# A change to a kernel

A Trainium2 kernel in raw Bass. Each change is traced through the code before it is run; then its result is given, and at the end why.

## The inputs

From the reference program:

~~~python
D_MODEL = 1024
BATCH = 1
SEQ = 256
DEPTH = 1
CHUNK = 64
Q_BLOCK = 128
HEAD_DIM = 64
N_HEADS_SB = 8
N_HEADS_FOX = 8
D_SB = N_HEADS_SB * HEAD_DIM
D_FOX = N_HEADS_FOX * HEAD_DIM
N_BRANCH = 2
IN_SIZES = (D_SB, D_SB, D_SB, D_SB,
            D_FOX, D_FOX, D_FOX, D_FOX,
            N_HEADS_FOX,
            N_BRANCH * D_MODEL)
D_IN = sum(IN_SIZES)
EPS = 1e-6
NEG_BIG = -1e30
D_MIX = D_MODEL
D_ATTN = D_MIX // 2
D_CONV = D_MIX - D_ATTN
N_HEADS = D_ATTN // HEAD_DIM
N_KV = 2
HPG = N_HEADS // N_KV
KV_DIM = N_KV * HEAD_DIM
N_MIX_GROUPS = D_MIX // HEAD_DIM
CONV_WIDTH = 3
CMP_LEN = 32
CMP_STRIDE = 16
CMP_HIDDEN = 256
SLC_LEN = 64
N_SELECT = 16
WINDOW = 512
N_BUCKETS = 32
MAX_DISTANCE = 128
N_GROUPS = 8
EXPERTS_PER_GROUP = 8
N_EXPERTS = N_GROUPS * EXPERTS_PER_GROUP
TOP_K = 2
D_EXPERT = D_MODEL // 2
MOE_BLOCK = 128
FORCED_SCORE = 1e4
N_IN = D_ATTN + 6 * KV_DIM + 3 * N_HEADS + 3 * D_CONV
_drawn_inputs = setup_inputs
def setup_inputs(seed=0):
    out = dict(first_inputs(seed))
    for name, value in second_inputs(seed + 1).items():
        if name != "x":
            out[name + "_2"] = value
    return out
def setup_inputs(seed=0):
    import zlib
    import numpy as np
    out = dict(_drawn_inputs(seed))
    spreads = {}
    factors = {'b_ada': 2.997,
     'norm_g': 5.418,
     'b_gate': 8.0,
     'b_ada_2': 3.965,
     'norm1_w_2': 5.784,
     'q_norm_w_2': 8.0,
     'k_norm_w_2': 8.0,
     'cmp_pos_k_2': 8.0,
     'cmp_pos_v_2': 3.098,
     'out_norm_w_2': 7.397,
     'norm2_w_2': 7.453,
     'b_group_2': 8.0,
     'b_expert_2': 8.0}
    for name, (base, spread) in spreads.items():
        noise = np.random.default_rng([zlib.crc32(name.encode()), seed]).standard_normal(out[name].shape)
        drawn = base * np.exp(spread * noise) if base else spread * noise
        out[name] = jnp.asarray(drawn.astype(out[name].dtype))
    for name, factor in factors.items():
        out[name] = (out[name] * factor).astype(out[name].dtype)
    return out
~~~

## The kernel

This version passes the check below. Parts that the changes do not touch are left out, as marked.

~~~python
from contextlib import ExitStack
import numpy as np
import concourse.bass as bass
from concourse import mybir
ALU = mybir.AluOpType
ACT = mybir.ActivationFunctionType
F32 = mybir.dt.float32
I32 = mybir.dt.int32
AX = mybir.AxisListType.X
P = 128
T = 256
TI = T // P
D = 1024
DC = D // P
HD = 64
H = 8
W5 = 512
EPS = 1e-6
NEG = -1e30
QSCALE = HD ** -0.5
NCMP = (T - 32) // 16 + 1
# ... lines 22 to 25 left out
ROUNDS = MAIN + 2 * T // SLOTS // ITEMS
# ... lines 27 to 29 left out
BROWS = 16
HTV_LAST = 4
FIRST_BANKS = (0, 1, 2, 5)
GROUPS = 3
AHEAD = 2
PAIRS, ALL_PAIRS = MAIN // 2, ROUNDS // 2
C_ID, C_INV, C_GE, C_LE, C_LT, C_ONE, C_GT, C_IOTA, C_S1, C_S1C, C_S2, C_S2C = [k * P for k in range(12)]
C_NM = 12 * P
C_NS = C_NM + 256
C_D64 = C_NS + P
C_D8 = C_D64 + 64
C_THR = C_D8 + 8
C_N = C_THR + 8
def constants():
    p = np.arange(P)[:, None]
    f = np.arange(P)[None, :]
    blocks = [p == f, (p + f >= 0) / 32.0, p >= f, p <= f, p < f, p >= 0 * f, p > f, f + 0 * p,
              f == p + 1, (p == 127) & (f == 0), f == p + 2, f == p - 126]
    f2 = np.arange(256)[None, :]
    blocks.append(np.where(128 + p - f2 >= 0, 0.0, NEG))
    blocks.append(np.where(p >= f, NEG, 0.0))
    blocks.append(np.tile(64.0 - np.arange(64), (P, 1)))
    blocks.append(np.tile(8.0 - np.arange(8), (P, 1)))
    blocks.append(np.tile(np.append(32.0 * np.arange(1, 8), 1e9), (P, 1)))
    return np.concatenate([np.asarray(b, np.float32) for b in blocks], 1)
def bucket_onehot():
    dist = 255 - np.arange(BM)
    n = np.maximum(dist, 0)
    nf = np.maximum(n, 1).astype(np.float32)
    large = 16 + (np.log(nf / np.float32(16)) / np.float32(np.log(8.0)) * np.float32(16)).astype(np.int32)
    b = np.where(n < 16, n, np.minimum(large, 31))
    b = np.where(dist < 0, 32, b)
    return (np.arange(33)[:, None] == b[None, :]).astype(np.float32)
def build(nc, t, out):
    with ExitStack() as ctx:
        def sb(name, cols, dt=F32, parts=P):
            return ctx.enter_context(nc.sbuf_tensor(name, [parts, cols], dt))
        def sem(name):
            return ctx.enter_context(nc.semaphore(name))
# ... lines 69 to 75 stand in the diff
        x = sb("x_sb", TI * D)
        flex = sb("flex", 4096)
        hT, zS, PT = flex[:, 0:DC * T], flex[:, 2048:2816], flex[:, 2816:3584]
        hoT_all = sb("hoT", BM)
        hoT = hoT_all[0:33, :]
# ... lines 81 to 86 left out
        Pb = sb("Pb", 2 * 384)
        R = sb("R", 384)
        U = sb("U", 2 * 384)
# ... lines 90 to 101 left out
        fl = sb("fl", 6 * 16)
# ... lines 103 to 114 left out
        def cc(o, n=P, parts=P):
            return cst[0:parts, o:o + n]
        IDN = cc(C_ID)
        def ar(o, n):
            return arena[:, o:o + n]
        qT = [ar(0, 1024), ar(2048, 1024)]
        kT = [ar(1024, 1024), ar(3072, 1024)]
        vv = [ar(4096, 1024), ar(5120, 1024)]
# ... lines 123 to 130 stand in the diff
        qkT = ar(6272, 1536)
        kvd = ar(7808, 1024)
        vS = ar(8832, 512)
        X = ar(9344, 1024)
        Hh = ar(10368, 512)
        HE = ar(10880, 512)
        HTk = ar(11392, 64)
        HTv = ar(11456, 512)
        kc = ar(11968, 128)
        kcT = ar(16000, 32)
        Vbd = ar(12112, 512)
        Pc = ar(12624, 512)
        PcT = ar(13136, 512)
        bgt = ar(13648, 1024)
        cu = ar(14672, 1024)
        bR = arena[0:8, 15360:15360 + BM]
        Sc = ar(15696, 256)
        G3 = ar(15952, 48)
        cw0 = ar(4736, 1024)
        cw1 = ar(7808, 1024)
        cw2 = ar(9344, 1024)
        sq = hT
        xe = ar(0, 1024)
        hE = ar(1024, 512)
        hA = ar(1536, 512)
        actT = ar(2048, 512)
        ye = ar(2560, 1024)
        sel, wsel, wc = (U[:, k * 256:(k + 1) * 256] for k in range(3))
        rL = Pb[:, 0:144]
        rE, rO1, rO2, rA = (Pb[:, 144 + k * P:144 + (k + 1) * P] for k in range(4))
        cmpi = Pb[:, 656:736]
# ... lines 162 to 167 left out
        def mslot(q):
# ... lines 169 to 174 left out
            return arena[:, (8192, 12288, 4096)[q - 2]:(8192, 12288, 4096)[q - 2] + 4096]
        def ahead_of(j, e, n):
            homes = [grow[:, 0:W5], grow[:, W5:D], ar(3584, W5), hoT_all[:, 0:W5], cst[:, C_S1:C_S1 + W5], wr[:, 0:W5]]
            homes += [spare[:, k * W5:(k + 1) * W5] for k in range(6)]
            homes += [grow[:, D:D + W5], grow[:, D + W5:2 * D], wrs[:, 0:W5], mod2p[:]]
            return homes[8 * j + 2 * e + n]
# ... lines 181 to 188 stand in the diff
        top_in = [sem(f"top_in{q}") for q in range(2)]
        h0_a, h0_v = sem("h0_a"), sem("h0_v")
        ring_in = [sem(f"ring_in{s}") for s in range(RING)]
        mring_in = [sem(f"mring_in{s}") for s in range(2 * ITEMS)]
        mring_free = sem("mring_free")
        first_in = [sem(f"first_in{j}") for j in range(3)]
        last_in = [sem(f"last_in{j}") for j in range(3)]
        second_free, third_in = sem("second_free"), sem("third_in")
        first_free, t_y, t_ye = sem("first_free"), sem("t_y"), sem("t_ye")
        (ld_id, ld_cst, ld_x, ld_rowsA, ld_rowsB, ld_rows1, ld_small, ld_grow, ld_pool, st_pool, st_out) = [
            sem(n) for n in ("ld_id", "ld_cst", "ld_x", "ld_rowsA", "ld_rowsB", "ld_rows1", "ld_small", "ld_grow",
                             "ld_pool", "st_pool", "st_out")]
        (ms_done, xn_done, xt_done, hta_done, htv_done, ab_done, mod_raw, cols_tr, c1_ok, colB_ok,
         c2_e, c2_ok, ab_ok, ab2_ok) = [
            sem(n) for n in ("ms_done", "xn_done", "xt_done", "hta_done", "htv_done", "ab_done",
                             "mod_raw", "cols_tr", "c1_ok", "colB_ok", "c2_e", "c2_ok", "ab_ok", "ab2_ok")]
        unit_done = [sem("unit_done0"), sem("unit_done1")]
        unit_free = [sem("unit_free0"), sem("unit_free1")]
        (misc_done, misc_free, mod_ok, mod2_sum, tr_done, tr_free, e_sig) = [
            sem(n) for n in ("misc_done", "misc_free", "mod_ok", "mod2_sum", "tr_done", "tr_free", "e_sig")]
        (st_half, st_z, st_zc, st_ln, st_L, st_Lm, st_c, st_w, st_pv) = [
            sem(n) for n in ("st_half", "st_z", "st_zc", "st_ln", "st_L", "st_Lm", "st_c", "st_w", "st_pv")]
        (fx_u, fx_z, fx_m, fx_p, fx_r, fx_fs, fx_sc, fx_pv) = [
            sem(n) for n in ("fx_u", "fx_z", "fx_m", "fx_p", "fx_r", "fx_fs", "fx_sc", "fx_pv")]
        names = ("f_e f_l f_lf ya_ok mg_ok x_ok sq_ok qk_ok cp_T cp_X cp_h cp_e cp_H cp_w2 cp_v cp_k cp_z cp_s "
                 "cp_x cp_p cp_n cv_w cv_w2 rb_ok pad_ok att_ok ld_bg bg_ok").split()
        (f_e, f_l, f_lf, ya_ok, mg_ok, x_ok, sq_ok, qk_ok, cp_T, cp_X, cp_h, cp_e, cp_H, cp_w2, cp_v, cp_k, cp_z,
         cp_s, cp_x, cp_p, cp_n, cv_w, cv_w2, rb_ok, pad_ok, att_ok, ld_bg, bg_ok) = [sem(n) for n in names]
# ... lines 217 to 222 stand in the diff
            sem(n) for n in ("m_sel", "m_wsel", "m_d", "m_xe", "m_e", "m_a", "m_at", "m_atc", "m_ye", "m_cb", "m_cbf",
                             "m_wt", "m_wc", "m_ch")]
        dve_ch, act_ch = sem("dve_chain"), sem("act_chain")
        def colchunk(w, c0, n=W5):
            return w[:, c0:c0 + n].rearrange("(c p) n -> p c n", p=P), (DC, n)
        w_in, w_in2 = t["w_in"][0], t["w_in_2"][0]
        ada, ada2 = t["w_ada"][0], t["w_ada_2"][0]
        ada_home = [ar(8192 * (1 - h), 8192).rearrange("p (c s n) -> p c s n", c=DC, s=2) for h in range(2)]
# ... lines 231 to 238 left out
        for w in (t["w_o_sb"][0], t["w_o_fox"][0]):
            chunks.append((w.rearrange("(c p) n -> p c n", p=P), (4, 1024)))
# ... lines 241 to 245 left out
        for w in (t["cmp_k_w1_2"][0], t["cmp_v_w1_2"][0]):
            chunks.append((w.rearrange("(j p) n -> p j n", p=P), (16, 256)))
# ... lines 248 to 258 left out
            a, b = chunks[n][1]
            return ringv(n)[:, 0:a * b].rearrange("p (a b) -> p a b", a=a)
        def unit_read(u):
            return unit_done[u % 2], u // 2 + 1
# ... lines 263 to 269 stand in the diff
        def rows(ap, c0, n):
            return bass.AP(tensor=ap.tensor, offset=ap.offset + c0, ap=[[0, P], [1, n]])
        def early(tile):
            return tile.rearrange("p (b n) -> p b n", b=2)[:, :, 0:256]
        def late(tile):
            return tile.rearrange("p (b n) -> p b n", b=2)[:, :, 256:384]
        Z_early = ps[:, 2, :].rearrange("p (b n) -> p b n", b=2)
        Z_late = ps[:, 3, 0:256].rearrange("p (b n) -> p b n", b=2)
        def diag(tile):
            return bass.AP(tensor=tile.tensor, offset=tile.offset, ap=[tile.ap[0], [256, 2], [1, P]])
# ... lines 280 to 309 left out
        def zb(buf, b):
            return buf[:, b * 384:(b + 1) * 384]
# ... lines 312 to 315 left out
        JA, JB = PT[:, 0:W5], Pb[:, 0:W5]
        block = ctx.enter_context(nc.Block())
        @block.sync
        def _(sp):
            sp.dma_start(cst[:, 0:2 * P], t["constants"][:, 0:2 * P]).then_inc(ld_id, 16)
# ... lines 321 to 329 left out
            for n in [mod2(0), proj(2), mod2(1)] + list(range(RING + 1, NCH)):
                if n >= RING:
                    sp.wait_ge(*read_by[n - RING])
                sp.dma_start(cview(n), chunks[n][0]).then_inc(ring_in[n % RING], 16)
            w1, w3, w2 = t["w1_2"][0], t["w3_2"][0], t["w2_2"][0]
            def load(half, g, e, expert):
                slots, _ = group_of(half, g)
                q = slots[e]
                w = (w1, w3, w2)[g][bass.ds(expert, 1)] if not isinstance(expert, int) else (w1, w3, w2)[g][expert:expert + 1]
# ... lines 339 to 351 left out
            first = [[read_by[NCH - 4]], [read_by[NCH - 3]], out_of_arena, [], [],
                     [read_by[NCH - 2]], [read_by[NCH - 1]], [(r_lg, 2)]]
            for g in range(2):
                for e in range(ITEMS):
# ... lines 356 to 358 left out
                    if g == 1 and e == 0:
                        sp.wait_ge(st_pool, ST_WR)
# ... lines 361 to 397 left out
            with sp.If(n_over > 0):
                with sp.Fori(PAIRS, ALL_PAIRS) as k:
                    pair(k, [sp.value_load(ids[0:1, bass.ds((k - PAIRS) * (2 * ITEMS) + e, 1)], min_val=0, max_val=NE - 1)
# ... lines 401 to 412 left out
        def _(pe):
            used = [0]
            units = [0]
            misc = [0]
# ... lines 417 to 425 left out
            def misc_bank():
                if misc[0]:
                    pe.wait_ge(misc_free, misc[0])
                misc[0] += 1
# ... lines 430 to 433 left out
            def mod_product(n, bank, done):
                chunk_in(n)
                for c in range(DC):
                    j = c % 4
                    mm = pe.matmul(ps[32 * j:32 * j + 32, bank, :], c32[:, c * 32:(c + 1) * 32], cview(n)[:, c, :],
                                   start=c < 4, stop=c >= 4, skip_group_check=True)
                mm.then_inc(done, 1)
            def keep_clock(n, bank):
                for _ in range(n):
                    pe.matmul(ps[:, bank, 0:256], IDN, cst[:, 0:256], start=True, stop=True)
            def to_features(src3, i, k):
                pe.wait_ge(xn_done, k)
                for c in range(DC):
                    mm = pe.transpose(ps[:, (2, 5)[i] + c // 4, (c % 4) * P:(c % 4 + 1) * P],
                                      src3[:, i, c * P:(c + 1) * P], IDN)
# ... lines 449 to 451 left out
            pe.transpose(ps[:, 7, 0:40], rowsA[0:40, :], cst[0:40, C_ID:C_ID + 40]).then_inc(cols_tr, 1)
            pe.wait_ge(c1_ok, 1)
            def first_modulation(h, k):
                pe.wait_ge(ada_in[h][k], 16)
                for c in (2 * k, 2 * k + 1):
                    for j in range(4):
                        mm = pe.matmul(ps[32 * j:32 * j + 32, 4, 0:256], c32[:, c * 32:(c + 1) * 32],
                                       ada_home[h][:, c, j // 2, (j % 2) * 256:(j % 2 + 1) * 256],
                                       start=c == 0, stop=c == DC - 1, skip_group_check=True)
                if k == 3:
                    mm.then_inc(mod_raw, 1)
            def first_columns(h):
                pe.wait_ge(mod_ok, h + 1)
                for m in range(2):
                    mm = pe.matmul(ps[:, 4, m:8:2], modt[:, m * P:(m + 1) * P], cst[:, C_ID:C_ID + P:32],
                                   start=True, stop=True, skip_group_check=True)
# ... lines 468 to 474 left out
            def first_unit(u, h, between=None):
# ... lines 476 to 481 left out
                for m2 in range(2):
# ... lines 483 to 485 left out
                    for c in range(4 * h, 4 * h + 4):
                        if u == 0 and m2 == 0:
                            first_ready(c)
                        mm = pe.matmul(ps[:, FIRST_BANKS[u], m2 * 256:(m2 + 1) * 256], cview(n)[:, c, o:o + P],
                                       hT3[:, c, :], start=c == 0 and m2 == 0, stop=c == DC - 1, skip_group_check=True)
# ... lines 491 to 508 left out
            pe.transpose(ps[:, 7, 0:116], rowsB[0:116, :], cst[0:116, C_ID:C_ID + 116]).then_inc(cols_tr, 1)
            def stationary_unit(n, half, between=None, moving=hT3, kc_=DC):
                b = unit_bank()
                for m2 in range(2):
                    if between is not None and m2 == 1:
                        between()
                    for c in range(kc_):
                        mm = pe.matmul(ps[:, b, m2 * 256:(m2 + 1) * 256],
                                       cview(n)[:, c, (2 * half + m2) * P:(2 * half + m2 + 1) * P],
                                       moving[:, c, :], start=c == 0, stop=c == kc_ - 1, skip_group_check=True)
                mm.then_inc(unit_done[b], 1)
            def token_unit(lhs3, i, rhs, kc_, n=W5, between=None):
                b = unit_bank()
                for c in range(kc_):
                    if between is not None and c == kc_ // 2:
                        between()
                    mm = pe.matmul(ps[:, b, 0:n], lhs3[:, c, i * P:(i + 1) * P], rhs[:, c, :],
                                   start=c == 0, stop=c == kc_ - 1, skip_group_check=True)
                mm.then_inc(unit_done[b], 1)
            def f_logits(i):
                if i == 0:
                    misc_bank()
                for c in range(DC):
                    mm = pe.matmul(ps[:, 7, i * 8:(i + 1) * 8], hT3[:, c, i * P:(i + 1) * P],
# ... lines 533 to 547 stand in the diff
                pe.wait_ge(mod2_sum, q + 1)
                if q in (4, 5):
                    mm = pe.matmul(ps[:, 7, :], cc(C_ONE), part[:], start=True, stop=True)
                elif 6 <= q < 10:
                    lo = 64 * (q % 2)
                    for c in range(DC):
                        mm = pe.matmul(ps[lo:lo + 64, 7, c:c + 1], part[:, c::DC], cst[:, C_ONE:C_ONE + 1],
                                       start=True, stop=True)
                else:
                    for m in range(4):
                        mm = pe.matmul(ps[:, 7, m:m + 1], part[:, m * P:(m + 1) * P], cst[:, C_ONE:C_ONE + 1],
                                       start=True, stop=True)
                mm.then_inc(misc_done, 1)
            def stick_scores(m):
                if m == 0:
                    pe.wait_ge(ld_cst, 16)
                    pe.wait_ge(unit_free[0], 2)
                    pe.wait_ge(unit_free[1], 2)
                else:
                    pe.wait_ge(st_w, m)
                kw = dict(stop=False, skip_group_check=True)
                for first in range(2):
# ... lines 570 to 572 left out
                    mm = pe.matmul(Z_early[:, b0, :], k0[:, 0:P], q0, start=first == 0, **kw)
                    mm2 = pe.matmul(Z_late[:, b1, :], k1[:, P:T], q1[:, P:T], start=first == 0, **kw)
                    if first == 0:
                        mm.then_inc(st_half, 1)
                        mm2.then_inc(st_half, 1)
                        pe.wait_ge(st_half, 2 * m + 2)
                mm.then_inc(st_z, 1)
                mm2.then_inc(st_z, 1)
# ... lines 581 to 593 stand in the diff
                pe.matmul(ps[:, 6, h * HD:(h + 1) * HD], w[:, blocks[1]:blocks[1] + P], v0, start=start0,
                          stop=False, skip_group_check=True)
                return pe.matmul(ps[:, 6, h * HD:(h + 1) * HD], w[:, blocks[2]:blocks[2] + P], v1, start=False,
                                 stop=False, skip_group_check=True)
            def pair_pv(w, v, m, start):
                o = (m % 2) * 256
                for j in range(2):
                    for b in range(2):
                        h = 2 * m + b
                        mm = pe.matmul(ps[64 * b:64 * b + 64, 5 + m // 2, o + j * P:o + 256], v[:, j, h * HD:(h + 1) * HD],
                                       w[:, b * 384 + j * 256:b * 384 + 256 + j * P], start=start and j == 0, stop=j == 1,
                                       skip_group_check=True)
                return mm
            def stick_pv(m):
                if m == 0:
                    pe.wait_ge(unit_free[0], 3)
                    pe.wait_ge(unit_free[1], 3)
                pe.wait_ge(st_w, m + 1)
                pair_pv(Pb, v3[0], m, m % 2 == 0).then_inc(st_pv, 1)
            def fox_scores(m):
                if m == 0:
                    pe.wait_ge(unit_free[0], 6)
                    pe.wait_ge(unit_free[1], 6)
                    pe.wait_ge(st_w, 4)
                else:
                    pe.wait_ge(fx_m, 2 * m)
                kw = dict(skip_group_check=True)
                kq = [(kT3[1][64 * b:64 * b + 64, m, :], qT3[1][64 * b:64 * b + 64, m, :]) for b in range(2)]
# ... lines 622 to 628 stand in the diff
                for c in range(3):
                    mm = pe.transpose(ps[:, 4, c * P:(c + 1) * P], zb(Pb, b)[:, c * P:(c + 1) * P], IDN)
                mm.then_inc(tr_done, 1)
            def fox_pv(m):
                if m == 0:
# ... lines 634 to 637 left out
                pair_pv(PT, v3[1], m, m % 2 == 0).then_inc(fx_pv, 1)
# ... lines 639 to 649 left out
            for u in range(3, 26):
# ... lines 651 to 660 left out
                    if q not in (2, 6):
                        stationary_unit(n, half, between)
                    else:
                        token_unit(hT3, half, cview(n), DC, between=between)
                if u == 3:
# ... lines 666 to 673 stand in the diff
                    fox_pv(u // 2 - 8)
                if u in (14, 16, 18, 20):
                    fox_scores(u // 2 - 7)
                if u in (15, 17, 19, 21):
                    fox_transposes(u - 15)
            def gate_row(k):
                misc_bank()
                if k % 2 == 0:
                    mod_product(ADAG + k // 2, 7, misc_done)
                else:
                    pe.matmul(ps[:, 7, :], cc(C_INV), modt[:], start=True, stop=True).then_inc(misc_done, 1)
            def rel_bias(n0, n1):
                misc_bank()
                pe.matmul(ps[0:8, 7, 0:n1 - n0], rbx[0:33, :], hoT[0:33, n0:n1], start=True,
                          stop=True).then_inc(misc_done, 1)
# ... lines 689 to 719 left out
            def qk_transposes(i):
                pe.wait_ge(qk_ok, i + 1)
                for blocks in (range(4), range(4, 6)):
                    tr_bank()
                    for c in blocks:
                        mm = pe.transpose(ps[:, 4, (c % 4) * P:(c % 4 + 1) * P],
                                          QK4[:, i, 2 * c:2 * c + 2, :].rearrange("p h d -> p (h d)"), IDN)
# ... lines 727 to 737 left out
            for kv in range(2):
                for g in range(2):
                    for i in range(TI):
                        mm = pe.transpose(ps[:, 2 + kv, g * 256 + i * P:g * 256 + (i + 1) * P],
                                          kvd6[:, i, kv, g, :, :].rearrange("p a d -> p (a d)"), IDN)
# ... lines 743 to 751 left out
            def attn_scores(w):
                m, a = w // 2, w % 2
                if w:
                    pe.wait_ge(fx_m, 8 + 2 * w)
                qk = [(qkT3[64 * g:64 * g + 64, m, :], qkT3[64 * g:64 * g + 64, 4 + a, :]) for g in range(2)]
                for g, (q, k) in enumerate(qk):
                    pe.matmul(ps[:, 2 + g, 0:P], q[:, 0:P], k[:, 0:P], start=True, stop=False, skip_group_check=True)
                for g, (q, k) in enumerate(qk):
                    pe.matmul(ps[:, 2 + g, P:384], q[:, P:T], k[:, 0:T], start=False, stop=True,
                              skip_group_check=True).then_inc(fx_z, 1)
            attn_tr = {}
            def attn_pv(w, g):
                m, a = w // 2, w % 2
                pe.wait_ge(tr_free, attn_tr[2 * w + g] + 1)
                pv(zb(PT, g), vS4[:, a, 0, g * HD:(g + 1) * HD], vS4[:, a, 1, g * HD:(g + 1) * HD], 4 * g + m,
# ... lines 767 to 770 left out
            def features_shift():
                pe.wait_ge(misc_free, misc[0])
                pe.wait_ge(wsh_ok, 1)
                for c in range(DC):
                    mm = pe.matmul(ps[:, 7, 144:216], cc(C_ONE), wrs[:, c * 72:(c + 1) * 72], start=c == 0,
# ... lines 776 to 779 left out
            for w in range(10):
                if w == 1:
                    pe.wait_ge(cp_X, 4)
                    pe.wait_ge(misc_free, misc[0])
# ... lines 784 to 788 left out
                if w == 7:
                    pe.wait_ge(cv_w, 4)
                    for i in range(TI):
                        b = unit_bank()
                        terms = [(C_S1, 1, i), (C_S2, 0, i)] + ([(C_S1C, 1, 0), (C_S2C, 0, 0)] if i else [])
                        for k, (o, wi, i2) in enumerate(terms):
                            mm = pe.matmul(ps[:, b, :], cc(o), cwp[wi][:, i2, :], start=k == 0,
# ... lines 796 to 826 left out
                if w == 4:
                    pe.wait_ge(cp_k, 1)
                    tr_bank()
                    pe.transpose(ps[:, 4, 0:16], kc[0:16, :], cst[0:16, C_ID:C_ID + 16]).then_inc(tr_done, 1)
                    k_tr = trs[0]
                if w == 5:
                    pe.wait_ge(misc_free, misc[0])
# ... lines 834 to 868 left out
            for n in range(2):
                chunk_in(WO2 + n)
                for c in range(4, DC):
                    pe.matmul(ps[:, banks[n], :], hT3[:, c, 0:P], cview(WO2 + n)[:, c, :], start=c == 4, stop=False,
                              skip_group_check=True)
# ... lines 874 to 877 left out
            for n in range(2):
                for c in range(4):
                    mm = pe.matmul(ps[:, banks[n], :], hT3[:, c, 0:P], cview(WO2 + n)[:, c, :], start=False, stop=c == 3,
                                   skip_group_check=True)
# ... lines 882 to 901 left out
            for c in range(DC):
                if c == 4:
                    pe.wait_ge(ld_pool, LD_WR)
# ... lines 905 to 928 left out
            pe.matmul(ps[:, 7, RK + 64:RK + P], cc(C_LT), A3[:, 1, :], start=False, stop=True).then_inc(r_rk, 1)
# ... lines 930 to 944 left out
            def round_(k, half, first=False, last=False, second=False):
# ... lines 946 to 955 left out
                for g in range(2):
# ... lines 957 to 968 left out
                    for c in range(DC):
# ... lines 970 to 975 left out
                        for e in range(ITEMS):
                            mm = pe.matmul(ps[32 * e:32 * e + 32, g, :], xe3[:, c, 32 * e:32 * e + 32],
                                           mslot(slots[e])[:, c * W5:(c + 1) * W5], start=c == 0, stop=c == DC - 1,
                                           skip_group_check=True)
# ... lines 980 to 984 left out
                for j in range(4):
                    mm = pe.transpose(ps[:, 6, j * P:(j + 1) * P], hA[:, j::4], IDN)
# ... lines 987 to 992 left out
                for j in range(4):
                    if first and j < AHEAD:
                        pe.wait_ge(first_in[j], 16 * 2 * ITEMS)
                    elif j < 3 and (first or last):
                        pe.wait_ge((first_in if first else last_in)[j], 16 * ITEMS)
                    elif j == 3 or j == 0:
                        for q in slots:
                            pe.wait_ge(mring_in[q], landed(k, fill))
                    for n in range(2):
                        for e in range(ITEMS):
                            o = (j - AHEAD if first else j) * D + n * W5
                            w = ahead_of(j, e, n) if first and j < AHEAD else mslot(slots[e])[:, o:o + W5]
                            mm = pe.matmul(ps[32 * e:32 * e + 32, 2 + n, :], actT3[:, j, 32 * e:32 * e + 32], w,
                                           start=j == 0, stop=j == 3, skip_group_check=True)
# ... lines 1007 to 1040 left out
        def _(act):
# ... lines 1042 to 1053 left out
            def to_hT(a, i, k, bank=(2, 5)):
                act.wait_ge(xt_done, k)
                for c in range(4):
# ... lines 1057 to 1059 left out
                    elif a[1] is None:
# ... lines 1061 to 1077 left out
            act.activation(colB[:, 120:128], colB[:, 0:8], ACT.Exp, scale=-1.0).then_inc(c2_e, 1)
            def unit_wait(u):
                act.wait_ge(unit_done[u % 2], u // 2 + 1)
            def unit_copy(u):
# ... lines 1082 to 1086 left out
                elif q in (1, 5):
# ... lines 1088 to 1096 left out
                squares(JA, x3[:, i, n * W5:(n + 1) * W5], D, ssum[:, o:o + 1])
                squares(JB, xn3[:, i, n * W5:(n + 1) * W5], D, ssum[:, o + 1:o + 2])
            def stick_soft(m):
                act.wait_ge(st_zc, m + 1)
# ... lines 1101 to 1111 stand in the diff
                    act.wait_ge(tr_done, pt_done)
                z, p = zb(zS, b), zb(Pb, b)
                act.activation(p[:, 0:P], z[:, 0:P], ACT.Exp, bias=MX[:, 16 + 2 * b:17 + 2 * b],
                               accum_out=SM[:, sm(k):sm(k) + 1])
                act.activation(p[:, P:384], z[:, P:384], ACT.Exp, bias=MX[:, 17 + 2 * b:18 + 2 * b],
# ... lines 1117 to 1120 left out
            def p_copy(b, pv_need):
# ... lines 1122 to 1124 left out
                act.copy(zb(PT, b), ps[:, 4, 0:384]).then_inc(tr_free, 1)
                trs[0] += 1
            def soft_scale(k):
                act.wait_ge(fx_r, k + 1)
                p = zb(Pb, k % 2)
# ... lines 1130 to 1132 left out
            for u in range(26):
# ... lines 1134 to 1138 left out
                if u < 24:
# ... lines 1140 to 1142 left out
                    elif q in (3, 7):
                        unit_wait(u)
                        act.activation(sz3[q // 4][:, u % 2, :], ps[:, u % 2, :], ACT.Exp, scale=-1.0).then_inc(e_sig, 1)
                    else:
# ... lines 1147 to 1149 left out
                        for m2 in range(2):
                            c = 2 * (u - 16) + m2
                            ins = act.activation(gate(u - 16)[:, m2 * 256:(m2 + 1) * 256],
                                                 ps[:, u % 2, m2 * 256:(m2 + 1) * 256], ACT.Exp, scale=-1.0,
                                                 bias=bgn[:, c:c + 1])
                        ins.then_inc(unit_free[u % 2], 1)
                if u == 3:
                    act.wait_ge(f_e, 1)
                    link(act.activation(fl[:, 32:48], fl[:, 32:48], ACT.Exp))
                    act.activation(fl[:, 32:48], fl[:, 32:48], ACT.Ln, bias=1.0).then_inc(f_l, 1)
# ... lines 1160 to 1177 left out
            for i in range(TI):
                for k in range(3):
# ... lines 1180 to 1192 left out
                    elif k == 1:
                        act.copy(vS4[:, 1, i, :], src[:, 128:256])
                        act.copy(QK4[:, i, 10:12, :], src[:, 0:128].rearrange("p (h d) -> p h d", h=2))
                        act.activation(G3[:, i * 24:(i + 1) * 24], src[:, 256:280], ACT.Exp, scale=-1.0) \
# ... lines 1197 to 1230 left out
            for w in range(10):
# ... lines 1232 to 1243 left out
                if w == 1:
                    act.wait_ge(cp_h, 1)
                    act.activation(HE[0:64, 0:256], ps[0:64, 7, 0:256], ACT.Exp, scale=-1.0).then_inc(cp_e, 1)
# ... lines 1247 to 1265 left out
                if w == 5:
                    act.wait_ge(cp_s, 1)
                    act.activation(Pc4[:, :, :, 0:16], Sc4, ACT.Exp).then_inc(cp_x, 1)
# ... lines 1269 to 1296 left out
            for i in range(TI):
                for n in range(2):
                    act.wait_ge(x_ok, 4 + 2 * i + n + 1)
                    act.wait_ge(ms_done, n_ms[0])
                    squares(U[:, 0:W5], x3[:, i, n * W5:(n + 1) * W5], D, ssum[:, 12 + 2 * i + n:13 + 2 * i + n])
                    if i == n == 1:
                        x_columns(1, 1, 2)
                    elif i == 1:
# ... lines 1305 to 1307 left out
                    elif n == 1:
                        x_columns(0, 0)
            normed(1)
            for i in range(TI):
                act.wait_ge(r_s, i + 1)
                act.activation(rG[:, 8 * i:8 * i + 8], rG[:, 8 * i:8 * i + 8], ACT.Exp)
                act.activation(rt[:, 8 + i:9 + i], rt[:, 6 + i:7 + i], ACT.Exp).then_inc(r_e, 1)
            def round_(it):
# ... lines 1316 to 1322 left out
                act.activation(hE, ps[:, 0, :], ACT.Exp, scale=-1.0).then_inc(m_e, 1)
# ... lines 1324 to 1333 left out
        def _(dve):
# ... lines 1335 to 1339 left out
            def bc(ap, n):
                return bass.AP(tensor=ap.tensor, offset=ap.offset, ap=list(ap.ap) + [[0, n]])
# ... lines 1342 to 1355 left out
            def to_hT(a, i, k, bank=(3, 6)):
                dve.wait_ge(xt_done, k)
                for c in range(4, DC):
# ... lines 1359 to 1361 left out
                    elif a[1] is None:
# ... lines 1363 to 1373 left out
            def first_features(h):
# ... lines 1375 to 1384 left out
                for c in range(o, o + 4):
                    dve.tensor_scalar(hT3[:, c, P:T], ps[:, 5 + h, (c % 4) * P:(c % 4 + 1) * P], ab[:, c:c + 1],
# ... lines 1387 to 1403 left out
            def stick_split(m):
# ... lines 1405 to 1407 left out
                dve.tensor_scalar(early(zS), Z_early, 40.0, None, ALU.min)
                dve.tensor_scalar(late(zS), Z_late, 40.0, None, ALU.min).then_inc(st_zc, 1)
                dve.tensor_scalar(early(U[:]), Z_early, 40.0, -40.0, ALU.max, ALU.add)
                link(dve.tensor_scalar(late(U[:]), Z_late, 40.0, -40.0, ALU.max, ALU.add))
            def stick_log(m):
                dve.wait_ge(st_ln, m + 1)
# ... lines 1414 to 1419 stand in the diff
                    dve.wait_ge(fx_p, k - 1)
                z = zb(zS, b)
                dve.tensor_tensor_reduce(z[:, 0:P], ps[:, 2 + b, 0:P], bias0, 1.0, -3e38, ALU.add, ALU.max,
                                         MX[:, 2 * b:2 * b + 1])
                link(dve.tensor_tensor_reduce(z[:, P:384], ps[:, 2 + b, P:384], bias1, 1.0, -3e38, ALU.add, ALU.max,
                                              MX[:, 2 * b + 1:2 * b + 2]))
                dve.tensor_scalar(MX[:, 16 + 2 * b:18 + 2 * b], MX[:, 2 * b:2 * b + 2], -1.0, None, ALU.mult) \
                    .then_inc(fx_m, 1)
            def gate_raw():
                dve.wait_ge(misc_done, misc[0] + 1)
                dve.tensor_copy(modt[:], ps[:, 7, :]).then_inc(misc_free, 1)
                misc[0] += 1
            def mod_row(o):
                dve.wait_ge(misc_done, misc[0] + 1)
                dve.tensor_tensor(grow[:, o:o + W5], grow[:, o:o + W5], ps[:, 7, :], ALU.add).then_inc(misc_free, 1)
                misc[0] += 1
# ... lines 1436 to 1451 left out
            misc = [0]
            dve.wait_ge(c2_ok, 1)
            for u in range(26):
                q = u // 2
                if u == 3:
                    dve.wait_ge(misc_done, 1)
                    dve.wait_ge(ld_small, 16 * 11)
                    f2 = fl[:, 0:16].rearrange("p (i h) -> p i h", i=2)
                    b2 = bass.AP(tensor=bfr[:].tensor, offset=bfr[:].offset, ap=[bfr[:].ap[0], [0, 2], [1, 8]])
                    dve.tensor_tensor(f2, ps[:, 7, 0:16].rearrange("p (i h) -> p i h", i=2), b2,
                                      ALU.add).then_inc(misc_free, 1)
                    misc[0] += 1
                    dve.wait_ge(misc_free, 1)
                    link(dve.tensor_scalar(fl[:, 16:32], fl[:, 0:16], -1.0, None, ALU.mult))
                    dve.tensor_tensor(fl[:, 32:48], fl[:, 0:16], fl[:, 16:32], ALU.min).then_inc(f_e, 1)
                    dve.wait_ge(f_l, 1)
                    dve.scalar_tensor_tensor(fl[:, 48:64], fl[:, 16:32], 0.0, fl[:, 32:48], ALU.max,
                                             ALU.add).then_inc(f_lf, 1)
# ... lines 1470 to 1472 left out
                if u % 2 == 1 and 5 <= u < 5 + 2 * MODQ:
# ... lines 1474 to 1478 left out
                    elif k >= 6:
                        lo, o = 64 * (k % 2), DC * ((k - 6) // 2)
                        dve.wait_ge(misc_done, misc[0] + 1)
                        dve.tensor_tensor(mod2c[lo:lo + 64, 24 + o:32 + o], ps[lo:lo + 64, 7, 0:DC],
                                          pcol[lo:lo + 64, o:o + DC], ALU.add).then_inc(misc_free, 1)
                        misc[0] += 1
                    else:
                        dve.wait_ge(misc_done, misc[0] + 1)
# ... lines 1487 to 1502 stand in the diff
                        dve.reciprocal(CO[:, 2 * k:2 * k + 2], SM[:, 2 * k:2 * k + 2]).then_inc(fx_r, 1)
                if u in (6, 7, 14, 15):
                    s = sz3[q // 4][:, u % 2, :]
                    dve.wait_ge(e_sig, (u - 5) if u < 8 else (u - 11))
# ... lines 1507 to 1534 left out
            for b in range(2):
                for j in range(4):
# ... lines 1537 to 1543 left out
                    if u in (28, 29):
                        lo, n_ = (0, W5) if u == 28 else (W5, BM - W5)
                        dve.wait_ge(misc_done, misc[0] + 1)
                        dve.tensor_copy(bR[:, lo:lo + n_], ps[0:8, 7, 0:n_]).then_inc(misc_free, 1)
                        misc[0] += 1
# ... lines 1549 to 1608 left out
            for kv in range(2):
                for a in range(2):
# ... lines 1611 to 1613 left out
                    t_in = bass.AP(tensor=src.tensor, offset=src.offset + a, ap=[pstep, [2, 16], [256, 2], [16, NCMP]])
                    pos = colB[lo:lo + 64, 80 + 16 * kv:96 + 16 * kv]
                    p_in = bass.AP(tensor=pos.tensor, offset=pos.offset, ap=[pos.ap[0], [1, 16], [0, 2], [0, NCMP]])
# ... lines 1617 to 1620 left out
            dve.wait_ge(ld_pool, LD_BIAS)
            for w in range(10):
# ... lines 1623 to 1627 left out
                if w < 8:
                    m, a = w // 2, w % 2
                    for g in range(2):
                        row_max(8 + 2 * w + g, g, B[:, 4 * g + m, P:256], B[:, 4 * g + m, 0:256])
# ... lines 1632 to 1684 left out
            for half in (1, 0):
# ... lines 1686 to 1690 left out
                for i in range(TI):
                    dst = xn3[:, i, half * W5:(half + 1) * W5].rearrange("p (h d) -> p h d", d=HD)
                    src = dst if half else ps[:, 5 + i, :].rearrange("p (h d) -> p h d", d=HD)
                    dve.tensor_tensor(dst, src, bc(r[:, i * H:(i + 1) * H], HD), ALU.mult).then_inc(xn_done, 1)
# ... lines 1695 to 1770 left out
            dve.tensor_copy(hT3[:, 6:8, P:T], ps[:, 3, 256:512].rearrange("p (c t) -> p c t", c=2)).then_inc(hx_v, 1)
# ... lines 1772 to 1835 left out
            def round_(it, first=False, last=False, further=None):
# ... lines 1837 to 1870 left out
                elif not last:
# ... lines 1872 to 1923 left out
        def _(pool):
# ... lines 1925 to 1949 left out
            pool.dma_start(cst[:, 2 * P:], t["constants"][:, 2 * P:]).then_inc(ld_cst, 16)
            pool.memset(rbx[:], NEG).then_inc(rb_ok, 1)
# ... lines 1952 to 1959 left out
            def below_diagonal(tile):
                return pool.affine_select(out=diag(tile), in_=diag(tile), compare_op=ALU.is_gt, fill=0.0, base=0,
                                          pattern=[[0, 2], [1, P]], channel_multiplier=-1)
            for m in range(H // 2):
# ... lines 1964 to 1985 stand in the diff
            pool.wait_ge(x_ok, 1)
            for q in range(0, P, BROWS):
                pool.dma_start(B[q:q + BROWS], bass.AP(tensor=bias_dram.tensor, offset=P - 1 - q,
                                                       ap=[[H * BM - 1, BROWS], [BM, H], [1, BW]])).then_inc(ld_pool, 16)
# ... lines 1990 to 1994 left out
            def over_72(col):
                return bass.AP(tensor=col.tensor, offset=col.offset, ap=[col.ap[0], [1, DC], [0, 72]])
# ... lines 1997 to 2000 left out
            pool.dma_start(wr_dram.rearrange("(p c) n -> p (c n)", p=P), wr[:]).then_inc(st_pool, 16)
            pool.wait_ge(ld_pool, LD_BIAS)
            for k in range(3):
                pool.dma_start(cw[:, k * W5:(k + 1) * W5], rows(t["conv_w_2"], k * W5, W5)).then_inc(ld_pool, 16)
            pool.wait_ge(ld_pool, LD_CW)
# ... lines 2006 to 2010 left out
            pool.wait_ge(st_pool, ST_WR)
            pool.wait_ge(wsum_done, 1)
            pool.dma_start(wrs3, wr_dram.rearrange("(c p) n -> p c n", p=P)).then_inc(ld_pool, 16)
# ... lines 2014 to 2017 left out
def kernel(**inputs):
# ... lines 2019 to 2024 left out
    arrays["b_gate_columns"] = _np.ascontiguousarray(arrays.pop("b_gate").reshape(2 * DC, P).T)
# ... lines 2026 to 2028 left out
    t = {n: nc.dram_tensor(f"in_{n}_dram", a.shape, F32, kind="ExternalInput").ap() for n, a in arrays.items()}
    out = nc.dram_tensor("out_0_dram", (1, T, D), F32, kind="ExternalOutput").ap()
# ... lines 2031 to 2033 left out
~~~

## The check

Each version is built for the chip and then run in the instruction-level simulator with its race detector on. The run must end, and the outputs must be finite and agree with the reference within bounds. A version can fail by a data race, a semaphore race, a deadlock, NaN or inf, wrong values, a read of memory that it has not written, or a refusal by the build. The simulator fills memory that was never written with NaN and refuses most reads of bytes that still belong to an earlier tile.

## Change 1, to the kernel above

~~~diff
--- before.py
+++ after.py
@@ -69,7 +69,6 @@
         ps = ctx.enter_context(nc.psum_tensor("ps", [P, 8, W5], F32))
         bias_dram = nc.dram_tensor("bias_dram", [BROWS, H, BM], F32).ap()
         wr_dram = nc.dram_tensor("wr_dram", [D, 72], F32).ap()
-        f_dram = nc.dram_tensor("f_dram", [H, 2 * P], F32).ap()
         ring = sb("ring", RING * 4096)
         arena = sb("arena", 16384)
         cst = sb("cst", C_N)
@@ -123,8 +122,6 @@
         sz = [ar(6144, 1024), ar(7168, 1024)]
         gates = ar(8192, 4096)
         fg = ar(14336, 1024)
-        FB = ar(12288, H * 2 * P)
-        F8 = arena[0:8, 15360:15360 + 2 * P]
         B = ar(0, H * BW).rearrange("p (h f) -> p h f", h=H)
         cw = ar(3200, 1536)
         QK = ar(4736, 1536)
@@ -181,8 +178,8 @@
         def group_of(half, g):
             n = GROUPS * half + g
             return [4 * (n % 2) + e for e in range(ITEMS)], n // 2
-        ST_BIAS, ST_WR = (16 * n for n in (2, 3))
-        LD_BIAS, LD_CW, LD_WR = (16 * n for n in (9, 12, 13))
+        ST_BIAS, ST_WR = (16 * n for n in (1, 2))
+        LD_BIAS, LD_CW, LD_WR = (16 * n for n in (8, 11, 12))
         def landed(k, fill):
             return k * (16 * GROUPS) + 16 * (fill + 1)
         ada_in = [[sem(f"ada_in{h}{k}") for k in range(4)] for h in range(2)]
@@ -217,6 +214,7 @@
         (r_lg, r_s, r_e, r_A, r_rk, r_nb, r_st, r_ci, r_it, ids_ok, r_rn, r_xn) = [
             sem(n) for n in ("r_lg", "r_s", "r_e", "r_A", "r_rk", "r_nb", "r_st", "r_ci", "r_it", "ids_ok", "r_rn", "r_xn")]
         gr_sum = sem("gr_sum")
+        st_cm = sem("st_cm")
         wsh_ok, wsc_ok, wsum_done = [sem(n) for n in ("wsh_ok", "wsc_ok", "wsum_done")]
         hx_a, hx_v, o_ch, m_xa, m_xv = [sem(n) for n in ("hx_a", "hx_v", "o_ch", "m_xa", "m_xv")]
         (m_sel, m_wsel, m_d, m_xe, m_e, m_a, m_at, m_atc, m_ye, m_cb, m_cbf, m_wt, m_wc, m_ch) = [
@@ -263,7 +261,7 @@
         read_by = []
         for q in range(12):
             read_by += [unit_read(2 * q + 1)] + ([(mod2_sum, q + 1)] if q < MODQ else [])
-        read_by += [(misc_done, 13), (misc_done, 15), unit_read(27), unit_read(31), unit_read(34), unit_read(35),
+        read_by += [(misc_done, 12), (misc_done, 14), unit_read(27), unit_read(31), unit_read(34), unit_read(35),
                     unit_read(39), unit_read(40), unit_read(41), (cp_h, 1), (cp_h, 1),
                     unit_read(43), (mod2_sum, 11), unit_read(45), (mod2_sum, 12), unit_read(47), unit_read(52), unit_read(53)]
         assert len(read_by) == NCH
@@ -533,15 +531,6 @@
                                    wf[:, c * 8:(c + 1) * 8], start=c == 0, stop=c == DC - 1)
                 if i:
                     mm.then_inc(misc_done, 1)
-            def forget_sums():
-                misc_bank()
-                pe.wait_ge(ld_cst, 16)
-                pe.wait_ge(f_lf, 1)
-                le, one = cc(C_LE), C_ONE - C_LE
-                sums = bass.AP(tensor=le.tensor, offset=le.offset, ap=[le.ap[0], [one, 2], [1, P]])
-                pe.matmul(ps[0:8, 7, 0:2 * P], fl[:, 48:56], sums, start=True, stop=False, skip_group_check=True)
-                pe.matmul(ps[0:8, 7, P:2 * P], fl[:, 56:64], le, start=False, stop=True,
-                          skip_group_check=True).then_inc(misc_done, 1)
             def mod2_out(q):
                 misc_bank()
                 part = mod2b[q % 2]
@@ -581,13 +570,9 @@
             def stick_after(m):
                 pe.wait_ge(st_Lm, 2 * m + 2)
                 kw = dict(start=False, skip_group_check=True)
-                never = cc(C_NS)
-                never2 = bass.AP(tensor=never.tensor, offset=never.offset, ap=[never.ap[0], [0, 2], [1, P]])
+                pe.matmul(Z_late, cc(C_GE), late(PT), stop=True, **kw)
                 pe.matmul(Z_early, cc(C_GE), early(PT), stop=False, **kw)
-                pe.matmul(Z_late, cc(C_GE), late(PT), stop=False, **kw)
-                pe.matmul(Z_early[:, :, P:256], cc(C_ONE), late(PT), stop=True, **kw)
-                pe.matmul(Z_early[:, :, 0:P], IDN, never2, stop=True, **kw)
-                pe.matmul(Z_late, IDN, never2, stop=True, **kw).then_inc(st_c, 1)
+                pe.matmul(Z_early[:, :, P:256], cc(C_ONE), late(PT), stop=True, **kw).then_inc(st_c, 1)
             def pv(w, v0, v1, h, blocks, start0):
                 pe.matmul(ps[:, 5, h * HD:(h + 1) * HD], w[:, blocks[0]:blocks[0] + P], v0, start=start0,
                           stop=False, skip_group_check=True)
@@ -622,7 +607,14 @@
                 for b, (k, q) in enumerate(kq):
                     pe.matmul(ps[:, 2 + b, 0:P], q[:, 0:P], k[:, 0:P], start=True, stop=False, **kw)
                 for b, (k, q) in enumerate(kq):
-                    pe.matmul(ps[:, 2 + b, P:384], q[:, P:T], k[:, 0:T], start=False, stop=True, **kw).then_inc(fx_z, 1)
+                    pe.matmul(ps[:, 2 + b, P:384], q[:, P:T], k[:, 0:T], start=False, stop=False, **kw)
+                for b in range(2):
+                    pe.wait_ge(fx_u, 2 * m + b + 1)
+                    u = zb(U, b)
+                    twice = bass.AP(tensor=u.tensor, offset=u.offset, ap=[u.ap[0], [0, 2], [1, P]])
+                    pe.matmul(ps[:, 2 + b, 0:256], cc(C_ONE), twice, start=False, stop=True, **kw)
+                    pe.matmul(ps[:, 2 + b, 256:384], cc(C_ONE), u[:, P:256], start=False, stop=False, **kw)
+                    pe.matmul(ps[:, 2 + b, 256:384], cc(C_ONE), u[:, 256:384], start=False, stop=True, **kw).then_inc(fx_z, 1)
             def p_transposes(k, b, ready):
                 tr_bank()
                 pe.wait_ge(ready, k + 1)
@@ -666,8 +658,6 @@
                     f_logits(1)
                 if u % 2 == 1 and 5 <= u < 5 + 2 * MODQ:
                     mod2_out(u // 2 - 2)
-                if u == 7:
-                    forget_sums()
                 if u in (4, 6, 8, 10):
                     stick_scores(u // 2 - 2)
                 if u in (16, 18, 20, 22):
@@ -1101,11 +1091,12 @@
                 link(act.activation(zS, zS, ACT.Exp))
                 act.activation(zS, zS, ACT.Ln, bias=1.0).then_inc(st_ln, 1)
             def stick_weight(m):
-                act.wait_ge(st_c, m + 1)
+                act.wait_ge(st_cm, 2 * m + 1)
                 if m:
                     act.wait_ge(st_pv, m)
-                act.activation(early(Pb), Z_early, ACT.Exp)
-                act.activation(late(Pb), Z_late, ACT.Exp).then_inc(st_w, 1)
+                act.activation(late(Pb), Z_late, ACT.Exp)
+                act.wait_ge(st_cm, 2 * m + 2)
+                act.activation(early(Pb), Z_early, ACT.Exp).then_inc(st_w, 1)
             def soft_exp(k, b, pt_done):
                 act.wait_ge(fx_m, k + 1)
                 if pt_done is not None:
@@ -1414,6 +1405,12 @@
                 if m:
                     dve.wait_ge(st_c, m)
                 dve.scalar_tensor_tensor(PT, zS, -1.0, U[:], ALU.mult, ALU.subtract).then_inc(st_L, 1)
+            def stick_never(m):
+                never = cc(C_NS)
+                never2 = bass.AP(tensor=never.tensor, offset=never.offset, ap=[never.ap[0], [0, 2], [1, P]])
+                dve.wait_ge(st_c, m + 1)
+                for z in (Z_late, Z_early[:, :, 0:P]):
+                    dve.tensor_tensor(z, z, never2, ALU.add).then_inc(st_cm, 1)
             def row_max(k, b, bias0, bias1):
                 dve.wait_ge(fx_z, k + 1)
                 if k >= 2:
@@ -1487,16 +1484,13 @@
                         dve.tensor_tensor(mod2c[:, 4 * k:4 * k + 4], ps[:, 7, 0:4], colB[:, 8 + 4 * k:12 + 4 * k],
                                           ALU.add).then_inc(misc_free, 1)
                         misc[0] += 1
-                if u == 7:
-                    dve.wait_ge(misc_done, misc[0] + 1)
-                    dve.tensor_copy(F8, ps[0:8, 7, 0:2 * P]).then_inc(misc_free, 1)
-                    misc[0] += 1
+                if u in (6, 8, 10, 12):
+                    stick_never(u // 2 - 3)
                 if u in (4, 6, 8, 10):
                     stick_split(u // 2 - 2)
                 if u in (14, 16, 18, 20):
                     for b in range(2):
-                        dve.wait_ge(fx_u, u - 13 + b)
-                        row_max(u - 14 + b, b, zb(U, b)[:, 0:P], zb(U, b)[:, P:384])
+                        row_max(u - 14 + b, b, cst[:, C_NM + P:C_NM + 256], cst[:, C_NM:C_NM + 256])
                     mod2_part((u - 1) // 2, (u - 1) % 2)
                     for k in (u - 14, u - 13):
                         dve.wait_ge(fx_p, k + 1)
@@ -1964,22 +1958,16 @@
                 pool.wait_ge(st_L, m + 1)
                 for b in range(2):
                     below_diagonal(zb(PT, b)).then_inc(st_Lm, 1)
-                if m == 1:
-                    pool.wait_ge(misc_free, 4)
-                    pool.dma_start(f_dram, F8).then_inc(st_pool, 16)
-                elif m == 2:
-                    pool.wait_ge(st_pool, 16)
-                    pool.dma_start(FB, bass.AP(tensor=f_dram.tensor, offset=f_dram.offset,
-                                               ap=[[0, P], [1, H * 2 * P]])).then_inc(ld_pool, 16)
-            pool.wait_ge(ld_pool, 16)
+            pool.wait_ge(f_lf, 1)
             pool.wait_ge(ld_cst, 16)
             for h in range(H):
                 if h >= 2:
-                    pool.wait_ge(fx_m, h - 1)
-                u, f = zb(U, h % 2), FB[:, h * 2 * P:(h + 1) * 2 * P]
-                pool.tensor_tensor(u[:, 0:P], f[:, 0:P], cst[:, C_NM + P:C_NM + 2 * P], ALU.add)
-                pool.tensor_tensor(u[:, P:384], f, cst[:, C_NM:C_NM + 2 * P], ALU.add).then_inc(fx_u, 1)
-            pool.wait_ge(misc_free, 18)
+                    pool.wait_ge(fx_z, h - 1)
+                u = zb(U, h % 2)
+                pool.tensor_scalar(u[:, 0:P], cc(C_LE), fl[:, 48 + h:49 + h], None, ALU.mult)
+                pool.tensor_scalar(u[:, P:256], cc(C_ONE), fl[:, 48 + h:49 + h], None, ALU.mult)
+                pool.tensor_scalar(u[:, 256:384], cc(C_LE), fl[:, 56 + h:57 + h], None, ALU.mult).then_inc(fx_u, 1)
+            pool.wait_ge(misc_free, 17)
             pool.dma_start(bias_dram.rearrange("q h m -> h q m"),
                            bass.AP(tensor=bR.tensor, offset=bR.offset, ap=[bR.ap[0], [0, BROWS], [1, BM]])).then_inc(st_pool, 16)
             pool.wait_ge(st_pool, ST_BIAS)
~~~

### Trace

1. The hunks, in order.
- The DRAM tensor `f_dram` and the arena views `FB` (12288, 2048 columns) and `F8` (15360, 256 columns) go.
- `ST_*` and `LD_*` drop by 16 each; the semaphore `st_cm` is new.
- Two `misc_done` entries in `read_by` drop by one.
- `forget_sums` and its call at u == 7 go (bank 7, `misc_done`).
- `stick_after` is reordered and loses its two mask matmuls (banks 2, 3, `st_c`).
- `fox_scores` gains matmuls over `U` (banks 2, 3, `fx_u`, `fx_z`).
- `stick_weight` waits on `st_cm`, late part first.
- `stick_never` is new on the Vector engine, at u = 6, 8, 10, 12; the `F8` copy goes; `row_max` takes its bias from `cst`.
- Pool loses the `F8`/`FB` DMAs, fills `U` with `tensor_scalar`, waits on `f_lf` and `fx_z`, and uses `misc_free` 17.

2. Do the DMA counts add up? Stores on `st_pool` were `F8`, bias, `wr`; now bias is 16 and `wr` is 32, and `ST_BIAS, ST_WR` are 16 and 32. Loads on `ld_pool` were `FB` plus 128/16 = 8 pieces of `B`, giving 9; now 8, then three `cw` loads make 11 and `wrs` makes 12. The constants 8, 11, 12 match.

3. Do the `misc` counts add up? `f_logits` gives 1. The old 13 for the first gate chunk fits one logit, ten `mod2_out`, one forget, then `gate_row(0)`. Without the forget, `gate_row(0)` is 12 and `gate_row(2)` is 14, as `read_by` now says. Four gate rows end at 15, and two `rel_bias` products at 17, which is Pool's new wait before it reads `bR`. PE and Vector both drop exactly one step at u == 7, so their own counters still agree. Absolute values in unseen lines cannot be checked.

4. Is the forget bias still the same number? Old: key f in block 0 got the sum over p <= f of `fl[:, 48+h]`; a key in block 1 got the whole block-0 sum plus the running sum of `fl[:, 56+h]`. New: `u[:, 0:P]` is `C_LE` times `fl[:, 48+h]`, and `cc(C_ONE)` as stationary sums it over partitions into every query row. `twice` repeats it for columns 0:128 (query block 0) and 128:256 (query block 1, keys 0). Columns 256:384 receive `u[:, P:256]` (total) and `u[:, 256:384]` (running sum of block 1). The causal mask comes from `cst[:, C_NM...]`, the same two slices Pool added before. The values agree.

5. Does the accumulation hold? In bank 2+b the first product has `start=True` on 0:128 and clears the whole bank's bits. The second has `start=False` on 128:384, finds clear bits and overwrites. Every column 0:384 then has its bit set, so the three new products add. The two heads lie in separate banks. The 3-D moving operand against a 2-D output has the form of the removed `forget_sums` operand `sums`, and `never2` used a zero step as a moving operand; both ran.

6. `U` ownership. Its last stick reader is `stick_log(3)`, which increments `st_L`; Pool's loop waits `st_L` 4 before the fill. Then h = 0 and 1 fill both halves. h = 2 waits `fx_z` 1, incremented by the last matmul that read half 0; PE matmuls complete in program order, so the two earlier reads are done. h = 7 waits `fx_z` 6, set by head 5, the previous user of half 1. PE waits `fx_u` 1, 2, then 3, 4, up to 8. No circle: `fox_scores(1)` needs fills 2 and 3, which need `fx_z` 1 and 2 from `fox_scores(0)`. Only the third `tensor_scalar` carries `fx_u`; its completion needs every Q7 core, and each core works its instructions in order on its own partitions, so the first two writes have landed.

7. Are `fl` and the constants present for Pool? `fl[:, 48:64]` is written by the `scalar_tensor_tensor` that increments `f_lf`, and Pool waits `f_lf` 1; `C_LE` and `C_ONE` are behind `ld_cst` 16. PE had that wait in the removed block too, but `stick_scores(0)` at u = 4 keeps `pe.wait_ge(ld_cst, 16)`, before any use at u = 5. The Vector engine reads `C_NS` after `st_c` and `C_NM` after `fx_z`, both from PE after that wait.

8. Operand rules. Pool's operands `U`, `cst`, `fl` are all SBUF. `stick_never` has one PSUM input and one SBUF input, writes fp32 to PSUM, and all shapes are [128, 2, 128].

9. Can `stick_never` collide in PSUM? `dve.wait_ge(st_c, m + 1)` follows the last matmul into banks 2 and 3. The first add touches bank 3 and makes `st_cm` 2m+1; ScalarE then reads bank 3 while the Vector engine adds in bank 2. ScalarE reads bank 2 only at 2m+2. PE's next write waits `st_w` m+1, now on the early exponential, which follows the late one in a strict FIFO. `fox_scores(0)` waits `st_w` 4. Nothing accumulates on the engine-written words: the next scores start with `start=True`.

10. Is the mask the same? NS was added to `Z_early[:, :, 0:P]` and `Z_late` through the identity; the same halves are added now, after all triangular sums. The exponential of about -1e30 is 0, finite.

11. Does the new Vector wait deadlock? At u = 6 `stick_never(0)` stands directly before `stick_split(1)`, which needs scores that need `st_w` 1, which needs `st_c` 1. So `st_c` 1 already had to arrive with the Vector engine at that point. The same holds at 8 and 10. At 12 `st_c` 4 needs `stick_log(3)` to lie earlier on the Vector queue; its call is not printed.

12. ScalarE's new dependence: `stick_weight(m)` needs the Vector engine to reach u = 6+2m. Before u = 8 it must pass `dve.wait_ge(e_sig, (u - 5))` at u = 7, value 2, from ScalarE's unit-7 exponential. If `stick_weight(1)` stood ahead of that exponential at u = 7, the two would wait on each other. Its call lies in lines left out; a place at the end of u = 7 or at u = 8 is free of this. The printed lines show no cycle.

13. Bank reuse in fox: `fx_m` 2m still precedes the next writes, and `row_max` reads bank 2 after its own `fx_z` while PE fills bank 3. `fx_z` still gains two per m, so `attn_scores` and its k = 8.. counts hold.

14. Weighing: counts, values and bank order all close. The riskiest new access is the Vector add into banks 2 and 3 between PE and ScalarE, closed by `act.wait_ge(st_cm, 2 * m + 1)` and `act.wait_ge(st_cm, 2 * m + 2)`. The residual risk is a cycle through unprinted call sites. The forecast is a pass.

Verdict before the run: it passes the check (chance of passing: 83 in 100).

### Result

The version passed the check. It also gave the right result on a Trainium2 chip.

## Why change 1 passed

A near version produced NaN or inf:

~~~text
NonfiniteError: dt.float32@ps_set+1024:[[4096, 128], [1, 512]]_acted has 212 nonfinite elements, 0.323486328125%
~~~

From that version to this one (the hunks that bear on the fault; 3 others are left out):

~~~diff
--- before.py
+++ after.py
@@ -36,5 +36,6 @@
 C_ID, C_INV, C_GE, C_LE, C_LT, C_ONE, C_GT, C_IOTA, C_S1, C_S1C, C_S2, C_S2C = [k * P for k in range(12)]
 C_NM = 12 * P
-C_D64 = C_NM + 256
+C_NS = C_NM + 256
+C_D64 = C_NS + P
 C_D8 = C_D64 + 64
 C_THR = C_D8 + 8
@@ -47,4 +48,5 @@
     f2 = np.arange(256)[None, :]
     blocks.append(np.where(128 + p - f2 >= 0, 0.0, NEG))
+    blocks.append(np.where(p >= f, NEG, 0.0))
     blocks.append(np.tile(64.0 - np.arange(64), (P, 1)))
     blocks.append(np.tile(8.0 - np.arange(8), (P, 1)))
@@ -1090,9 +1092,10 @@
                 act.activation(zS, zS, ACT.Ln, bias=1.0).then_inc(st_ln, 1)
             def stick_weight(m):
-                act.wait_ge(st_c, m + 1)
+                act.wait_ge(st_cm, 2 * m + 1)
                 if m:
                     act.wait_ge(st_pv, m)
-                act.activation(early(Pb), Z_early, ACT.Exp)
-                act.activation(late(Pb), Z_late, ACT.Exp).then_inc(st_w, 1)
+                act.activation(late(Pb), Z_late, ACT.Exp)
+                act.wait_ge(st_cm, 2 * m + 2)
+                act.activation(early(Pb), Z_early, ACT.Exp).then_inc(st_w, 1)
             def soft_exp(k, b, pt_done):
                 act.wait_ge(fx_m, k + 1)
@@ -1403,4 +1406,10 @@
                     dve.wait_ge(st_c, m)
                 dve.scalar_tensor_tensor(PT, zS, -1.0, U[:], ALU.mult, ALU.subtract).then_inc(st_L, 1)
+            def stick_never(m):
+                never = cc(C_NS)
+                never2 = bass.AP(tensor=never.tensor, offset=never.offset, ap=[never.ap[0], [0, 2], [1, P]])
+                dve.wait_ge(st_c, m + 1)
+                for z in (Z_late, Z_early[:, :, 0:P]):
+                    dve.tensor_tensor(z, z, never2, ALU.add).then_inc(st_cm, 1)
             def row_max(k, b, bias0, bias1):
                 dve.wait_ge(fx_z, k + 1)
@@ -1476,4 +1485,6 @@
                                           ALU.add).then_inc(misc_free, 1)
                         misc[0] += 1
+                if u in (6, 8, 10, 12):
+                    stick_never(u // 2 - 3)
                 if u in (4, 6, 8, 10):
                     stick_split(u // 2 - 2)
@@ -1948,7 +1959,4 @@
                 for b in range(2):
                     below_diagonal(zb(PT, b)).then_inc(st_Lm, 1)
-                pool.wait_ge(st_w, m + 1)
-                for b in range(2):
-                    below_diagonal(zb(Pb, b)).then_inc(st_wm, 1)
             pool.wait_ge(f_lf, 1)
             pool.wait_ge(ld_cst, 16)
~~~

The easiest place to break was the causal mask of the stick branch, which moves off the tensor engine. It holds because `dve.tensor_tensor(z, z, never2, ALU.add)` still adds -1e30 to the forbidden words of `Z_late` and `Z_early[:, :, 0:P]` before the exponential that reads them. `act.wait_ge(st_cm, 2 * m + 1)` and `act.wait_ge(st_cm, 2 * m + 2)` hold each `ACT.Exp` until its bank is masked. The exponential of about -1e30 is 0.

The near version had no such add. It ran `act.activation(early(Pb), Z_early, ACT.Exp)` straight after `st_c` and zeroed the forbidden half later, with `below_diagonal(zb(Pb, b))` on Pool. Its message names `ps_set+1024` with `[[4096, 128], [1, 512]]`: element 1024 is 2 × 512, so bank 2, which is `Z_early`. 212 of 65,536 elements is the printed percentage. The scores above the diagonal are unbounded, so their exponential likely overflowed fp32.

The rule comes from the code and the message: here the check counts a non-finite result of the exponential, even one a later fill would discard. Whether that fill would have rescued the near version on a chip is not run.

The trace in hindsight. The forecast was right. Steps 9 and 10 decided it: the mask lands after the triangular sums, each exponential waits for it, and the result is "0, finite". Step 10 did not say that the exponential of unmasked scores can be non-finite, which the near version's run shows. Step 3's "ten `mod2_out`" was inferred, since `MODQ` is not printed, and absolute counts rested on unseen lines. Step 11 rested on the unprinted `stick_log` call and the unprinted opening of `stick_split`; step 12 rested on the unprinted `stick_weight` call. The pass settles the doubts about those counts and cycles for this build.

To carry over. When a change moves a causal mask across an exponential of unbounded scores, check that the mask is still added before the exponential reads the scores and that a wait orders the two; zeroing afterwards can leave overflow on the way.
